# A change to a kernel

A Trainium2 kernel in Tile. Each change is traced through the code before it is run; then its result is given, and at the end why.

## The inputs

From the reference program:

~~~python
D_MODEL = 1024
BATCH = 1
SEQ = 512
DEPTH = 1
HEAD_DIM = 64
GDN_HEADS = 6
GDN_CONV = 4
GDN_CHUNK = 64
GDN_WIDTH = GDN_HEADS * HEAD_DIM
NSA_HEADS = 6
NSA_KV_HEADS = 2
NSA_GROUP = NSA_HEADS // NSA_KV_HEADS
NSA_WIDTH = NSA_HEADS * HEAD_DIM
NSA_KV_WIDTH = NSA_KV_HEADS * HEAD_DIM
CMP_LEN = 32
CMP_STRIDE = 16
CMP_HIDDEN = 256
SEL_BLOCK = 64
SEL_TOPK = 16
WINDOW = 512
Q_BLOCK = 128
FORCED_SCORE = 1e4
POOL_WINDOWS = (2, 4, 8, 16)
POOL_GROUP_DIM = 64
POOL_WIDTH = 4 * POOL_GROUP_DIM
D_MIX = GDN_WIDTH + NSA_WIDTH + POOL_WIDTH
IN_SPLITS = (3 * GDN_WIDTH, GDN_WIDTH, GDN_HEADS, GDN_HEADS, NSA_WIDTH, 6 * NSA_KV_WIDTH, 3 * NSA_HEADS, POOL_WIDTH)
D_IN = 3 * GDN_WIDTH + GDN_WIDTH + GDN_HEADS + GDN_HEADS + NSA_WIDTH + 6 * NSA_KV_WIDTH + 3 * NSA_HEADS + POOL_WIDTH
D_FF = 4 * D_MODEL
EPS = 1e-6
kernel_name = "hymba_gdn_nsa_pool_hybrid"
_drawn_inputs = setup_inputs
def setup_inputs(seed: int = 0) -> dict:
    key = jax.random.key(seed)
    keys = jax.random.split(key, 20)
    nrm = lambda k, shape, s: jax.random.normal(k, shape, jnp.float32) * s
    L = DEPTH
    x = nrm(keys[0], (BATCH, SEQ, D_MODEL), 1.0)
    norm_mix = 1.0 + nrm(keys[1], (L, D_MODEL), 0.02)
    w_in = nrm(keys[2], (L, D_MODEL, D_IN), D_MODEL ** -0.5)
    conv_w = nrm(keys[3], (L, GDN_CONV, 3 * GDN_WIDTH), GDN_CONV ** -0.5)
    a_log = jnp.log(jax.random.uniform(keys[4], (L, GDN_HEADS), jnp.float32, 1.0, 16.0))
    dt = jnp.exp(jax.random.uniform(keys[5], (L, GDN_HEADS), jnp.float32, math.log(1e-3), math.log(1e-1)))
    dt_bias = dt + jnp.log(-jnp.expm1(-dt))
    gdn_norm = 1.0 + nrm(keys[6], (L, HEAD_DIM), 0.02)
    nsa_q_norm = 1.0 + nrm(keys[7], (L, HEAD_DIM), 0.02)
    nsa_k_norm = 1.0 + nrm(keys[8], (L, 3, HEAD_DIM), 0.02)
    cmp_pos = nrm(keys[9], (L, 2, CMP_LEN, HEAD_DIM), 0.1)
    cmp_w1 = nrm(keys[10], (L, 2, CMP_LEN * HEAD_DIM, CMP_HIDDEN), (CMP_LEN * HEAD_DIM) ** -0.5)
    cmp_w2 = nrm(keys[11], (L, 2, CMP_HIDDEN, HEAD_DIM), CMP_HIDDEN ** -0.5)
    pool_w = nrm(keys[12], (L, len(POOL_WINDOWS), POOL_GROUP_DIM, POOL_GROUP_DIM), POOL_GROUP_DIM ** -0.5)
    pool_scale = 1.0 + nrm(keys[13], (L, POOL_WIDTH), 0.1)
    w_out = nrm(keys[14], (L, D_MIX, D_MODEL), (2 * DEPTH * D_MIX) ** -0.5)
    norm_ffn = 1.0 + nrm(keys[15], (L, D_MODEL), 0.02)
    w_ffn1 = nrm(keys[16], (L, D_MODEL, D_FF), D_MODEL ** -0.5)
    w_ffn2 = nrm(keys[17], (L, D_FF, D_MODEL), (2 * DEPTH * D_FF) ** -0.5)
    return {"x": x, "norm_mix": norm_mix, "w_in": w_in, "conv_w": conv_w, "a_log": a_log, "dt_bias": dt_bias,
            "gdn_norm": gdn_norm, "nsa_q_norm": nsa_q_norm, "nsa_k_norm": nsa_k_norm, "cmp_pos": cmp_pos,
            "cmp_w1": cmp_w1, "cmp_w2": cmp_w2, "pool_w": pool_w, "pool_scale": pool_scale, "w_out": w_out,
            "norm_ffn": norm_ffn, "w_ffn1": w_ffn1, "w_ffn2": w_ffn2}
def setup_inputs(seed=0):
    import zlib
    import numpy as np
    out = dict(_drawn_inputs(seed))
    spreads = {}
    factors = {'norm_mix': 4.423,
     'gdn_norm': 8.0,
     'nsa_q_norm': 8.0,
     'nsa_k_norm': 8.0,
     'cmp_pos': 11.716,
     'norm_ffn': 12.618,
     'pool_scale': 3.847}
    for name, (base, spread) in spreads.items():
        noise = np.random.default_rng([zlib.crc32(name.encode()), seed]).standard_normal(out[name].shape)
        drawn = base * np.exp(spread * noise) if base else spread * noise
        out[name] = __import__('jax').numpy.asarray(drawn.astype(out[name].dtype))
    for name, factor in factors.items():
        out[name] = (out[name] * factor).astype(out[name].dtype)
    return out
~~~

## The kernel

This version passes the check below. Parts that the changes do not touch are left out, as marked.

~~~python
from contextlib import ExitStack
import concourse.bass as bass
import concourse.tile as tile
from concourse import mybir
from concourse.bass import ts
from concourse.masks import make_identity
from concourse._compat import with_exitstack
F32 = mybir.dt.float32
F32R = mybir.dt.float32r
BF16 = mybir.dt.bfloat16
F16 = mybir.dt.float16
U16 = mybir.dt.uint16
I32 = mybir.dt.int32
AF = mybir.ActivationFunctionType
ALU = mybir.AluOpType
AX = mybir.AxisListType
PSUM = bass.MemoryType.PSUM
P = 128
T = 512
D = 1024
NT = T // P
KC = D // P
DFF = 4096
H = 6
HD = 64
NEG = -1e30
EPS = 1e-6
def f32v(ap):
    return ap.bitcast(F32)
@with_exitstack
def trunk_kernel(ctx, tc, x, norm_mix, w_in, conv_w, a_log, dt_bias, gdn_norm, nsa_q_norm, nsa_k_norm,
                 cmp_pos, cmp_w1, cmp_w2, pool_w, pool_scale, w_out, norm_ffn, w_ffn1, w_ffn2, out):
    nc = tc.nc
    V, S, G, PE, SY = nc.vector, nc.scalar, nc.gpsimd, nc.tensor, nc.sync
    def pool(name, bufs, side="left", space=None, reuse="tile"):
        kw = {} if space is None else {"space": space}
        return tc.tile_pool(name=name, bufs=bufs, side=side, reuse_waits=reuse, **kw)
    cst = ctx.enter_context(pool("cst", 1))
    sml = ctx.enter_context(pool("sml", 2))
    bank = ctx.enter_context(pool("bank", 1, space=PSUM))
    _n = [0]
    def nm(s):
        _n[0] += 1
        return f"{s}{_n[0]}"
    def banks(*ids):
        c = [0]
        def get():
            b_ = ids[c[0] % len(ids)]
            c[0] += 1
            return bank.tile([P, 512], F32, tag=f"b{b_}", name=nm("ps"))
        return get
# ... lines 52 to 55 left out
    def ctile(shape, dt, name):
        return cst.tile(shape, dt, tag=name, name=name)
    r2 = ctx.enter_context(pool("r2", 1))
    N2 = 25
    def t2(shape, name, dt=F32):
        return r2.tile(shape, dt, tag="t", name=nm(name), bufs=N2)
# ... lines 62 to 65 left out
    xin = xes.enter_context(pool("xin", 1, side="right"))
    ident = ctile([P, P], F32, "ident")
    make_identity(nc, ident)
    identb = ctile([P, P], BF16, "identb")
    rcp = ctile([P, 16], F32, "rcp")
    G.iota(rcp, [[1, 16]], base=1, channel_multiplier=0, allow_small_or_imprecise_dtypes=True)
    V.reciprocal(rcp, rcp)
    def bc(ap, name, n, tmp=True):
        t = xin.tile([P, n], F32, tag=name, name=name) if tmp else ctile([P, n], F32, name)
        SY.dma_start(t, ap.partition_broadcast(P))
        return t
    def rsqrt(y, a, n, p=P):
        V.tensor_single_scalar(y.bitcast(I32), a.bitcast(I32), 1, ALU.logical_shift_right)
        V.tensor_scalar(y.bitcast(I32), y.bitcast(I32), -1.0, float(0x5EF759DF - 0x80000000), ALU.mult, ALU.add)
        t = sml.tile([P, n], F32, tag=f"rs{n}", name=nm("rs"))[:p]
        for _ in range(3):
            if n == 1:
                V.scalar_tensor_tensor(t, y, a, y, ALU.mult, ALU.mult)
            else:
                V.tensor_tensor(t, y, y, ALU.mult)
                V.tensor_tensor(t, t, a, ALU.mult)
            V.scalar_tensor_tensor(y, t, -1.5, y, ALU.add, ALU.mult)
    late = []
    def load(parts, pl_=None, tag="", bufs=(1, 1, 4)):
# ... lines 90 to 92 left out
        hi, lo = (pl_.tile([P, nk, n], F32R, tag=t_ + tag, name=nm(t_), bufs=bufs[1]) for t_ in ("hi", "lo"))
        rs = []
        for k in range(0, nk, bufs[2]):
            r = pl_.tile([P, bufs[2], n], F32, tag="raw" + tag, name=nm("raw"), bufs=bufs[0])
            for c0, v in parts:
                late.append(SY.dma_start(r[:, :, c0:c0 + v.shape[-1]],
                                         v[k * P:(k + bufs[2]) * P].rearrange("(k p) n -> p k n", p=P)))
            rs.append((r, slice(k, k + bufs[2])))
        return rs, hi, lo
    def split(rs, hi, lo, e="AG"):
        for r, k in rs:
            {"A": S.copy, "V": V.tensor_copy, "G": G.tensor_copy}[e[0]](hi[:, k], r)
            {"V": V, "G": G}[e[1]].tensor_tensor(lo[:, k], r, f32v(hi[:, k]), ALU.subtract)
        return hi, lo
    def load_half(parts, tag="", bufs=(2, 2, 2), e="AG"):
        return split(*load(parts, tag=tag, bufs=bufs), e)
    def mm3(ps, ah, al, bh, bl, start, stop, **kw):
        PE.matmul(ps, ah, bh, start=start, stop=False, **kw)
        PE.matmul(ps, ah, bl, start=False, stop=False, **kw)
        PE.matmul(ps, al, bh, start=False, stop=stop, **kw)
    def split_rows(dst_h, dst_l, ps):
        S.copy(dst_h, ps)
        V.tensor_tensor(dst_l, ps, f32v(dst_h), ALU.subtract)
    kp = tc.keep_in_program_order
    def norm_sq(i):
        ss = sml.tile([P, 1], F32, tag="ss0", name=nm("ss"))
        sq = xin.tile([P, D], F32, tag="sq", name=nm("sq"))
        kp(S.activation(sq, xw[i], AF.Square, accum_out=ss))
        nr[i] = ss
    def norm_root(i):
        ss = nr[i]
        r, t = (sml.tile([P, 1], F32, tag=t_, name=nm(t_)) for t_ in ("r1", "rs1"))
# ... lines 125 to 135 left out
    def norm_b(i):
        scr = [t2([P, T], "scr") for _ in range(2)]
        for b in range(2):
            kp(V.scalar_tensor_tensor(scr[b], xt[i][b], nr[i][0], gmix[b], ALU.mult, ALU.mult))
        nps[i] = [pg() for _ in range(2)]
        for ps, sc in zip(nps[i], scr):
            for k in range(4):
                t_ = kp(PE.transpose(ps[:, ts(k, P)], sc[:, ts(k, P)], ident))
        return t_
    def norm_c(i):
        for q, ps in enumerate(nps[i]):
            c = slice(4 * q, 4 * q + 4), ts(i, P)
            p3 = ps.rearrange("p (k t) -> p k t", k=4)
            a_ = kp(S.copy(hTh[:, c[0], c[1]], p3))
            v_ = kp(V.tensor_tensor(hTl[:, c[0], c[1]], p3, f32v(hTh[:, c[0], c[1]]), ALU.subtract))
        return a_, v_
    hTh = hTp.tile([P, KC, T], F32R, tag="hTh", name="hTh")
    hTl = hTp.tile([P, KC, T], F32R, tag="hTl", name="hTl")
    win = w_in[0]
    slab_a = ([], [])
    def load_x(i):
        t = xin.tile([P, D], F32, tag=f"x{i}", name=f"x{i}")
        SY.dma_start(t, x[0, ts(i, P), :])
        xw[i] = t
        xt[i] = [t[:, ts(b, T)] for b in range(2)]
    def dma_a(q):
        rows = slice(512 * q, 512 * q + 512)
        return load([(0, win[rows, 1536:1804]), (268, win[rows, 2700:2718])], xin, f"a{q}")
    def hi_a(q):
        rs, hi, lo = ra[q]
        for r, k in rs:
            kp(S.copy(hi[:, k], r))
    def lo_a(q):
        rs, hi, lo = ra[q]
        for r, k in rs:
            kp(V.tensor_tensor(lo[:, k], r, f32v(hi[:, k]), ALU.subtract))
        for k in range(4):
            for c, t_ in enumerate((hi, lo)):
                slab_a[c].append(t_[:, k])
    xt, xw, ra, nr, nps = {}, {}, [], {}, {}
    one1 = xin.tile([1, 1], F32, tag="one1", name="one1")
# ... lines 177 to 179 left out
    grow = xin.tile([1, D], F32, tag="grow", name="grow")
    S.dma_start(grow, norm_mix[0:1, :])
    onep = xin.tile([1, P], F32, tag="onep", name="onep")
    V.memset(onep, 1.0)
    wps = pn()
    gmix = [pp_() for _ in range(2)]
    for n_ in (8, None, 8):
        if n_:
            for _ in range(n_):
                kp(PE.matmul(wps[:, 0:P], ident, ident, start=True, stop=True))
        else:
            for b in range(2):
                kp(PE.matmul(gmix[b], onep, grow[:, ts(b, T)], start=True, stop=True))
    for i in range(2):
        ra.append(dma_a(i))
        load_x(i + 1)
    load_x(3)
    BA = ctile([P, NT, 12], F32, "BA")
    gate = ctile([P, NT, 18], F32, "gate")
    aps = {}
    def proj_a(i, k0, k1):
        if k0 == 0:
            aps[i] = pm()
        ps = aps[i][:, :286]
        for k in range(k0, k1):
            ah, al = hTh[:, k, ts(i, P)], hTl[:, k, ts(i, P)]
            kp(PE.matmul(ps, ah, slab_a[0][k], start=k == 0, stop=False))
            kp(PE.matmul(ps, ah, slab_a[1][k], start=False, stop=False))
            kp(PE.matmul(ps, al, slab_a[0][k], start=False, stop=k == KC - 1))
    def block_mask(name, cond_pattern):
        t = ctile([P, P], F32, name)
        G.memset(t, 1.0)
        step, base, mult = cond_pattern
        G.affine_select(t, t, [[step, P]], ALU.is_ge, 0.0, base=base, channel_multiplier=mult)
        G.memset(t[0:64, 64:128], 0.0)
        G.memset(t[64:128, 0:64], 0.0)
        return t
    G.tensor_copy(identb, ident)
    sgt = block_mask("sgt", (-1, -1, 1))
    sle = block_mask("sle", (1, 0, -1))
    id2 = ctile([P, 64], F32, "id2")
    le64 = ctile([P, 64], F32, "le64")
    lvf = xin.tile([P, 7, 64], F32, tag="lvf", name="lvf")
    lv = ctile([P, 7, 64], U16, "lv")
    id16 = ctile([P, 64], F16, "id16")
    for p in range(2):
        h = slice(64 * p, 64 * p + 64)
        G.tensor_copy(id2[h], ident[h, h])
        G.tensor_copy(le64[h], sle[h, h])
    G.tensor_copy(id16, id2)
# ... lines 230 to 233 left out
    negf = xin.tile([P, P], F32, tag="negf", name="negf")
# ... lines 235 to 242 left out
    ngc = xin.tile([P, NT, 32], F32, tag="ngc", name="ngc")
# ... lines 244 to 250 left out
    G.affine_select(vld, vld, [[0, 1]], ALU.is_ge, 0.0, base=-31, channel_multiplier=1)
# ... lines 252 to 280 left out
    vrow = xin.tile([78, P], F32, tag="vrow", name="vrow")
# ... lines 282 to 286 left out
    ps = pn()
    PE.transpose(ps[:, :78], vrow, ident[:78, :78])
    vT = ctile([P, 78], F32, "vT")
    V.tensor_copy(vT, ps[:, :78])
    cwT = ctile([P, 36], F32, "cwT")
    V.tensor_scalar(cwT, vT[:, 0:36], 0.5, None, ALU.mult)
    qn_b = bc(nsa_q_norm[0], "qn_b", HD)
    kn_b = bc(nsa_k_norm[0].rearrange("a d -> (a d)"), "kn_b", 3 * HD)
# ... lines 295 to 300 left out
    gnh = ctile([P, HD], F32, "gnh")
    V.tensor_scalar(gnh, gn_b, 0.5, None, ALU.mult)
    for m in range(6):
        n = 1 << m
# ... lines 305 to 317 left out
        G.affine_select(v, v, [[2, 32], [0, 1]], ALU.is_ge, 0.0, base=0, channel_multiplier=-1)
    G.tensor_copy(lv, lvf)
    consts.close()
    yTh, yTl = [None] * KC, [None] * KC
    def y_tiles(cs):
        for c in cs:
            yTh[c], yTl[c] = t2([P, T], f"yTh{c}", F32R), t2([P, T], f"yTl{c}", F32R)
# ... lines 325 to 328 left out
    VC = ctile([96, 2, HD], F32, "VC")
    KCT = ctile([P, 2, 64], F32R, "KCT")
    kr = gdp.tile([P, NT, H, HD], F32, tag="kr", name="kr")
    qr = gdp.tile([P, NT, H, HD], F32, tag="qr", name="qr")
    vb = gdp.tile([P, NT, H, HD], F32, tag="vb", name="vb")
    zt = gdp.tile([P, NT, H, HD], F32, tag="zt", name="zt")
    def heads(ap, n):
        return ap.rearrange("p (h d) -> p h d", h=n)
    for i in range(NT):
        ps = aps[i]
# ... lines 339 to 345 left out
    def chunks(parts):
        for q in range(2):
            nsl[0] += 1
            hi, lo = load_half([(c0, v[4 * P * q:4 * P * q + 4 * P]) for c0, v in parts], e="AV")
            yield [(4 * q + k, hi[:, k], lo[:, k]) for k in range(4)]
    def proj_tok(parts, done):
        pss = [pm() for _ in range(2)]
        for ws in chunks(parts):
            for b, ps in enumerate(pss):
                for k, wh, wl in ws:
                    for i in range(2):
                        for n_, (a_, w_) in enumerate(((hTh, wh), (hTh, wl), (hTl, wh))):
                            PE.matmul(ps[:, ts(i, 256)], a_[:, k, ts(2 * b + i, P)], w_,
                                      start=(k == 0 and n_ == 0 and i == 0),
                                      stop=(k == KC - 1 and n_ == 2 and i == 1), skip_group_check=True)
                    yield 0.64
        done([ps.rearrange("p (i n) -> p i n", i=2) for ps in pss])
    def proj_feat(cols, done):
        pss = [pm() for _ in cols]
        for ws in chunks([(P * f, win[:, c:c + P]) for f, c in enumerate(cols)]
                         if len(cols) == 1 or cols[1] != cols[0] + P else [(0, win[:, cols[0]:cols[0] + 2 * P])]):
            for f, ps in enumerate(pss):
                for k, wh, wl in ws:
                    mm3(ps, wh[:, ts(f, P)], wl[:, ts(f, P)], hTh[:, k], hTl[:, k], k == 0, k == KC - 1)
                    yield 0.64
        yield from done(pss)
    Fs = {}
    def windows(pss):
        for a, ps in enumerate(pss):
            for kv in range(2):
                F = t2([P, 528], f"F{a}{kv}")
                G.memset(F[:, 504:528], 0.0)
                src = ps[64 * kv:64 * kv + 64]
                S.copy(F[0:64, 0:512], src)
                S.copy(F[64:128, 0:511], src[:, 1:512])
                Fs[a, kv] = F
        yield 0
    sp = ctile([P, NT, 12], F32, "sp")
    sp_e = ctile([P, NT, 12], F32, "sp_e")
    sp_u = ctile([P, NT, 12], F32, "sp_u")
    V.tensor_scalar(BA[:, :, 0:6], BA[:, :, 0:6], -1.0, None, ALU.mult)
    V.tensor_tensor(BA[:, :, 6:12], BA[:, :, 6:12], dt_b.unsqueeze(1).to_broadcast([P, NT, H]), ALU.add)
    V.scalar_tensor_tensor(sp_e, BA, -1.0, BA, ALU.mult, ALU.min)
    S.activation(sp_e, sp_e, AF.Exp)
    V.tensor_scalar(sp_u, sp_e, 1.0, None, ALU.add)
    S.activation(sp, sp_u, AF.Ln)
    V.tensor_scalar(sp_u, sp_u, -1.0, None, ALU.add)
    V.tensor_tensor(sp_e, sp_e, sp_u, ALU.subtract)
    V.tensor_tensor(sp, sp, sp_e, ALU.add)
    V.scalar_tensor_tensor(sp, BA, 0.0, sp, ALU.max, ALU.add)
    sbt = ctile([P, NT, H], F32, "sbt")
    S.activation(sbt, sp[:, :, 0:6], AF.Exp, scale=-0.5)
# ... lines 398 to 403 left out
    for n_, m_ in enumerate((sle, sgt, blk1)):
        PE.matmul(gsc[:, 24 * n_:24 * n_ + 24], m_, g2, start=True, stop=True)
    egc = ctile([P, 3, NT, H], F32, "egc")
    S.activation(egc.rearrange("p a i h -> p (a i h)"), gsc[:, 0:72], AF.Exp)
    ssk = ctile([P, NT, H], F32, "ssk")
    ssq = ctile([P, NT, H], F32, "ssq")
    def conv(kind, j, ps):
        t0 = {"q": 0, "k": 3, "v": 6}[kind] + j
        acc = t2([P, T], "acc")
        S.activation(acc, ps, AF.Copy, scale=cwT[:, 27 + t0:28 + t0])
# ... lines 414 to 418 left out
        V.scalar_tensor_tensor(acc, th, 1.0, acc, ALU.add, ALU.mult)
        tp = pn()
        for i in range(NT):
            PE.transpose(tp[:, ts(i, P)], acc[:, ts(i, P)], ident)
        t4 = tp.rearrange("p (i h d) -> p i h d", i=NT, h=2)
        hs = slice(2 * j, 2 * j + 2)
        if kind == "v":
# ... lines 426 to 428 left out
        S.copy(dst[:, :, hs, :], t4)
        S.activation(th, tp, AF.Square)
        V.tensor_reduce(ss[:, :, hs], th.rearrange("p (i h d) -> p i h d", i=NT, h=2), AX.X, ALU.add)
    def unit_norm(kind):
        ss, dst = (ssk, kr) if kind == "k" else (ssq, qr)
        V.tensor_scalar(ss, ss, 0.5, 0.5 * EPS, ALU.mult, ALU.add)
        rs = ctile([P, NT, H], F32, f"rs{kind}")
        rsqrt(rs.rearrange("p i h -> p (i h)"), ss.rearrange("p i h -> p (i h)"), 24)
        if kind == "k":
            V.tensor_tensor(rs, rs, sbt, ALU.mult)
        else:
            V.tensor_scalar(rs, rs, 0.125, None, ALU.mult)
        for i in range(NT):
            V.tensor_tensor(dst[:, i], dst[:, i], rs[:, i].unsqueeze(2).to_broadcast([P, H, HD]), ALU.mult)
    def prep_heads(src, kg, qn, dst):
        n = len(dst)
        X = [t2([P, 4, P], "X") for _ in range(NT)]
        for b in range(2):
            scr = t2([P, 2, 4, HD], "qks")
            s_ = scr[:, :, 0:n]
            ss = sml.tile([P, 2, n], F32, tag=f"ssp{n}", name=nm("ss"))
            r = sml.tile([P, 2, n], F32, tag=f"rp{n}", name=nm("r"))
# ... lines 451 to 454 left out
            if qn:
                V.tensor_scalar(r[:, :, 0:qn], r[:, :, 0:qn], 0.125, None, ALU.mult)
            V.tensor_tensor(s_, src[b], r.unsqueeze(3).to_broadcast([P, 2, n, HD]), ALU.mult)
            if qn < n:
# ... lines 459 to 465 left out
        for h, x0 in enumerate(dst):
            ps = pn()
            for i in range(NT):
                PE.transpose(ps[:, ts(i, P)], X[i][:, h, :], ident)
            XT[x0] = t2([P, T], "XT", F32R)
            if h < qn:
# ... lines 472 to 478 left out
    def flatten(a):
        f = [t2([P, 4, P], "fs", F32R) for _ in range(4)]
        for kv in range(2):
            fp = t2([P, 16, 32], "fp")
            v = Fs[a, kv].rearrange("p (n t) -> p n t", t=16)
            for hf in range(2):
                w = v[:, hf:hf + 32, :].rearrange("p n (j c) -> p j n c", c=2)[:, :, :, 0]
                V.tensor_tensor(fp[:, 8 * hf:8 * hf + 8], w,
                                vT[:, 38 + 16 * a + 8 * hf:46 + 16 * a + 8 * hf].unsqueeze(2).to_broadcast([P, 8, 32]),
                                ALU.add)
            for q in range(4):
# ... lines 490 to 494 left out
    def compress_half(a, q):
# ... lines 496 to 508 left out
        w2 = cmp_.tile([P, 2, HD], F32, tag="w2", name=nm("w2"))
        S.dma_start(w2, cmp_w2[0, a].rearrange("(m p) d -> p m d", p=P))
        hid = cmp_.tile([P, 256], F32, tag="hid", name=nm("hid"))
        S.copy(hid, acc[:, 0:256])
        hp_ = acc[:, 256:384]
        for m in range(2):
            PE.matmul(hp_[:, ts(m, 64)], hid[:, ts(m, P)], id2, start=True, stop=True)
        hh = cmp_.tile([P, 128], F32, tag="hh", name=nm("hh"))
        ht = cmp_.tile([P, 128], F32, tag="ht", name=nm("ht"))
# ... lines 518 to 520 left out
        if a == 0:
# ... lines 522 to 524 left out
            kcs = cmp_.tile([64, HD], F32, tag="kcs", name=nm("kcs"))
            ss = sml.tile([P, 1], F32, tag="ss1", name=nm("ss"))
            r = sml.tile([P, 1], F32, tag="r1", name=nm("r"))
# ... lines 528 to 531 left out
            kx = cmp_.tile([64, 2, P], F32, tag="hid", name=nm("kx"))
# ... lines 533 to 537 left out
            for b in range(2):
                PE.transpose(kq[:, ts(b, 64)], kx[:, b, :], ident[:64, :64])
            S.copy(KCT.rearrange("p k (b n) -> p b k n", b=2), kq[:, 0:128].rearrange("p (b k n) -> p b k n", b=2, k=2))
        else:
# ... lines 542 to 548 left out
    PW = ctile([P, 2, P], F32, "PW")
# ... lines 550 to 553 left out
    def pooling(f, ps):
        A = t2([P, 528], "pA")
        M = t2([P, T], "pM")
# ... lines 557 to 573 left out
        pp = pn()
        PE.matmul(pp, PW[:, f, :], M, start=True, stop=True)
        sc = vT[:, 36 + f:37 + f]
        S.activation(yTh[6 + f], pp, AF.Copy, scale=sc)
        V.scalar_tensor_tensor(yTl[6 + f], pp, sc, f32v(yTh[6 + f]), ALU.mult, ALU.subtract)
    def gate_z(c0, ps, src):
        for b in range(2):
            n = src[b].shape[-1]
            t = t2([P, 2, 256], "zs")[:, :, :n]
            S.activation(t, src[b], AF.Tanh, scale=0.5)
            zo = zt[:, 2 * b:2 * b + 2].rearrange("p i h d -> p i (h d)")[:, :, c0:c0 + n]
            V.scalar_tensor_tensor(zo, t, 1.0, src[b], ALU.add, ALU.mult)
            for i in range(2 * b, 2 * b + 2):
                z3 = zt[:, i, c0 // HD:(c0 + n) // HD, :]
                G.tensor_tensor(z3, z3, gnh.unsqueeze(1).to_broadcast([P, n // HD, HD]), ALU.mult)
    def vcopy(b0, pss):
        for b in range(2):
            if b not in Vt:
                Vt[b] = t2([P, 2, 4, HD], "Vt")
            S.copy(Vt[b][:, :, b0:b0 + 2, :], pss[b][:, :, 0:128].rearrange("p i (k d) -> p i k d", k=2))
    def conv_slab(cols):
        fs = {"q": 0, "k": 384, "v": 768, "u": 2718}
        def done(pss):
            for (kind, j), ps in zip(cols, pss):
                if kind == "u":
                    pooling(j, ps)
                else:
                    conv(kind, j, ps)
                    if kind != "v" and j == 2:
                        unit_norm(kind)
                yield 0.5
        yield from proj_feat([fs[k] + P * j for k, j in cols], done)
# ... lines 606 to 608 left out
    GB = dict(kT=2, D1=2, LT=4, QK=4, qdT=4, tmp=3, gls=2, vn=2, S=3, L16=4)
    for a in range(2):
        GB.update({f"X{a}": 1, f"IX{a}": 1, f"TT1{a}": 1, f"T{a}": 4, f"R{a}": 2})
    def bch(r):
        return r.unsqueeze(2).to_broadcast([P, H, HD])
    def bs(m):
        return m.unsqueeze(1).to_broadcast([P, 6, 64])
    def w1t(shape, name, tag=None, dt=F32):
        tag = tag or name
        pl_ = gs if tag in ("LT", "QK", "qdT", "gls", "vn", "S", "tmp") else gt
        return pl_.tile(shape, dt, tag=tag, name=nm(name), bufs=GB[tag])
    def hcol(s_):
        return 2 * (s_ % 3) + s_ // 3
    def v6(ps):
        return ps[:, 0:384].rearrange("p (s c) -> p s c", s=6)
    def head_T(src):
        ps = pp_()
        for j in range(3):
            PE.transpose(ps[:, ts(j, P)], src[:, 2 * j:2 * j + 2, :].rearrange("p a d -> p (a d)"), ident)
        return ps[:, 0:384].rearrange("p (j a t) -> p j a t", j=3, a=2)
    def decayed(dst, kT, qT, dec):
        for hp in range(2):
            kk = pp_()
            for j in range(3):
                for p in range(2):
                    PE.matmul(kk[halves[p], ts(j, 64)], kT[halves[hp], j, p], qT[halves[hp], j, p], start=True, stop=True)
            yield 0.3
            ss = slice(3 * hp, 3 * hp + 3)
            V.tensor_tensor(dst[:, ss], kk[:, 0:192].rearrange("p (s c) -> p s c", s=3), dec[:, ss], ALU.mult)
    def gdn_prep_k(i):
# ... lines 639 to 643 left out
        de = pp_()
        PE.matmul(de[:, 0:384], sgt, gU.rearrange("p a j c -> p (a j c)"), start=True, stop=False, skip_group_check=True)
        PE.matmul(de[:, 0:384], identb, bs(nm64), start=False, stop=True, skip_group_check=True)
        yield 0.9
        D1, LT = w1t([P, 6, 64], "D1"), w1t([P, 6, 64], "LT")
# ... lines 649 to 655 left out
        L16 = w1t([P, 6, 64], "L16", "L16", F16)
        V.tensor_scalar(L16, LT, -1.0, None, ALU.mult)
        grp[i] = dict(kT=kT, D1=D1, LT=LT, L16=L16)
        have.add(("k", i))
# ... lines 660 to 679 left out
    def sysmm(pb, lhsT, rhs):
        ps = pb()
        for s_ in range(6):
            for p in range(2):
                PE.matmul(ps[halves[p], ts(s_, 64)], lhsT(halves[p], s_), rhs(halves[p], s_), start=True, stop=True)
        return v6(ps)
    def at(t):
        return lambda h, s_: t[h, s_]
    WI = [[gt.tile([P, 6, 64], F16, tag=f"W{a}{m}", name=f"W{a}{m}") for m in range(7)] for a in range(2)]
# ... lines 689 to 692 left out
    def gdn_solve(i):
        d = grp[i]
        LT = d["LT"]
        ln = i % 2
        pb = (pga, pgb)[ln]
        def tl(name, tag, dt=F32):
            return w1t([P, 6, 64], name, f"{tag}{ln}", dt)
        T16, TT16 = WI[ln][0], WI[ln][6]
        V.copy_predicated(TT16, bs(lv[:, 6]), d["L16"])
        for m in range(6):
            W = WI[ln][m]
# ... lines 704 to 714 left out
        X, IX = tl("X", "X"), tl("IX", "IX")
        def residual():
            V.tensor_tensor(IX, bs(id2), X, ALU.subtract)
            r = tl("R", "R", F16)
            V.tensor_tensor(r, IX, sysmm(pb, lambda h, s_: LT[h, s_], at(X)), ALU.subtract)
            return r
# ... lines 721 to 739 left out
    def gdn_step(t, St):
        sides = []
        for a in range(2):
            if 0 <= t - a < 2 * NT:
                i, p = divmod(t - a, 2)
                sides.append((grp[i], i, halves[p], halves[1 - p], 3 * a, slice(a, H, 2)))
        rows, nrows = (slice(0, P), slice(0, P)) if len(sides) == 2 else sides[0][2:4]
        ps = ps_()
        p3 = ps[:, 0:384].rearrange("p (a s c) -> p a s c", a=2, s=3)
        for j in range(3):
            for d, i, h, nh, s0, hs in sides:
                PE.matmul(ps[h, ts(j, HD)], d["TT"][h, s0 + j], vb[h, i, hcol(s0 + j)], start=(j == 0), stop=False,
                          skip_group_check=True)
        for j in range(3):
            for d, i, h, nh, s0, hs in sides:
                PE.matmul(ps[h, ts(j, HD)], kr[h, i, s0 + j], St[h, j], start=False, stop=(j == 2),
                          skip_group_check=True)
        yield 0.4
        vn = w1t([P, 3, HD], "vn")
        V.tensor_copy(vn[rows], p3[rows, 0])
        Sn = St
        if t < 2 * NT:
# ... lines 762 to 765 left out
            for j in range(3):
                for d, i, h, nh, s0, hs in sides:
                    PE.matmul(ps[nh, 192 + HD * j:192 + HD * j + HD], qr[h, i, hcol(s0 + j)], vn[h, j], start=True, stop=True)
            if t == 0:
                V.memset(Sn[sides[0][2]], 0.0)
            V.tensor_tensor(Sn[nrows], p3[nrows, 1], gls[nrows], ALU.add)
            yield 0.2
        for a_ in range(2):
            for j in range(3):
                for d, i, h, nh, s0, hs in sides:
                    PE.matmul(ps[h, ts(j, HD)], (d["qdT"][h, s0 // 3, j], d["QK"][h, s0 + j])[a_],
                              (St[h, j], vn[h, j])[a_], start=(j == 0 and a_ == 0), stop=(j == 2 and a_ == 1),
                              skip_group_check=True)
        for d, i, h, nh, s0, hs in sides:
            S.copy(vb[h, i, hs], p3[h, 0])
        yield 0.4
        return Sn
    def gdn_out(i):
        o = vb[:, i]
        sq = w1t([P, H, HD], "sq", "tmp")
        ss = sml.tile([P, H], F32, tag="ss6", name=nm("ss"))
        r = sml.tile([P, H], F32, tag="r6", name=nm("r"))
# ... lines 788 to 793 left out
        ps = go()
        for j in range(3):
            PE.transpose(ps[:, ts(j, P)], o[:, 2 * j:2 * j + 2].rearrange("p a d -> p (a d)"), ident)
        for j in range(3):
            split_rows(yTh[j][:, ts(i, P)], yTl[j][:, ts(i, P)], ps[:, ts(j, P)])
    def now(gen):
        for _ in gen:
            pass
    def side_by_side(*tracks):
        tracks = [[0.0, n, g] for n, g in tracks]
        while tracks:
            blocked = set()
            while True:
                if len(blocked) == len(tracks):
                    blocked.clear()
                t = min((t for t in tracks if id(t) not in blocked), key=lambda t: t[0] / t[1])
                c = next(t[2], None)
                if c is None:
                    tracks.remove(t)
                    break
# ... lines 814 to 817 left out
    def tok4(ps, n):
        return [p_.rearrange("p i (h d) -> p i h d", h=n) for p_ in ps]
    def slabs():
# ... lines 821 to 828 left out
        yield from conv_slab((("u", 1),))
        prep_heads([zt[:, 2 * b:2 * b + 2, 0:4] for b in range(2)], None, 4, (0, 1, 2, 3))
        yield from proj_tok([(0, win[:, 1804:1932]), (128, win[:, 2188:2316])],
                            lambda ps: prep_heads(tok4(ps, 4), 1, 2, (4, 5, 6, 8)))
        def kw(ps):
            vcopy(0, ps)
            prep_heads([p_[:, :, 128:256].rearrange("p i (h d) -> p i h d", h=2) for p_ in ps], 2, 0, (10, 12))
        yield from proj_tok([(0, win[:, 2316:2572])], kw)
        def vw(ps):
            vcopy(2, ps)
            gate_z(0, ps, [p_[:, :, 128:256] for p_ in ps])
# ... lines 840 to 842 left out
    def until(*names):
        while not have.issuperset(names):
            yield -1
    def in_turn(gens):
        gens = list(gens)
        while gens:
            for g_ in list(gens):
                c = next(g_, None)
                if c is None:
                    gens.remove(g_)
                else:
                    yield c
    def solves():
        for i in range(2):
            yield from gdn_prep_k(i)
        for ab in ((0, 1), (2, 3)):
            yield from until(*(("k", i) for i in ab))
            yield from in_turn(gdn_solve(i) for i in ab)
            have.add(ab)
    def preps():
        yield from until("q")
        for i in range(4):
            if i == 2:
                yield from gdn_prep_k(2)
                yield from gdn_prep_k(3)
            yield from gdn_prep_q(i)
    def scans():
        yield from until("v")
        St = w1t([P, 3, HD], "S")
        V.memset(St, 0.0)
        for t in range(2 * NT + 1):
            yield from until((0, 1) if t < 4 else (2, 3))
            if t == 4:
                y_tiles((0, 1, 2))
            St = yield from gdn_step(t, St)
    def compress():
        yield from until("F")
        for a in range(2):
            for q in range(2):
                yield from compress_half(a, q)
    for c_ in ((("k", 0), ("k", 1)), (("k", 2), ("q", 0))):
        now(conv_slab(c_))
    first.close()
    slabs2 = late[-1]
    flat = []
    side_by_side((90, solves()), (100, preps()), (102.0, slabs()), (10, compress()), (80, scans()))
    for i in range(NT):
        gdn_out(i)
    rgt0.close()
    gte.close()
    x2p = ctx.enter_context(pool("x2p", 1, side="right"))
    x2 = [x2p.tile([P, D], F32, tag=f"x2{i}", name=f"x2{i}") for i in range(NT)]
    wr = ctx.enter_context(pool("wr", 2, side="right"))
    nwe = ExitStack()
    nw = nwe.enter_context(pool("nw", 2, side="right"))
    wop = [nwe.enter_context(pool(f"wo{n}", n, side="right")) for n in (4, 6)]
    gd.close()
    fe = ExitStack()
    wq = fe.enter_context(pool("wq", 2))
    pn, pt_, pa = banks(0, 1), banks(2, 6), banks(7)
    def cmp_probs(kv):
        s3 = nw.tile([P, 12, 32], F32, tag="s3", bufs=1, name=nm("s3"))
        for i0 in range(0, 12, 6):
            sc = pn()
            for n_ in range(i0, i0 + 6):
                PE.matmul(sc[:, ts(n_ - i0, 64)], XT[3 * kv + n_ // 4][:, ts(n_ % 4, P)], KCT[:, kv], start=(n_ == i0),
                          stop=(n_ == i0 + 5), skip_group_check=True)
            sv = sc[:, 0:384].rearrange("p (s b n) -> p b s n", b=2, n=32)
            V.tensor_tensor(s3[:, i0:i0 + 6], sv[:, 0], ngcb3.rearrange("p (s n) -> p s n", n=32)[:, i0:i0 + 6], ALU.add)
            V.tensor_tensor(s3[:, i0:i0 + 6], sv[:, 1], s3[:, i0:i0 + 6], ALU.add)
        mx = sml.tile([P, 12], F32, tag="mx12", name=nm("mx"))
        sm = sml.tile([P, 12], F32, tag="sm12", name=nm("sm"))
        pc = nw.tile([P, NT, 3, 32], F32, tag="pc", bufs=1, name=nm("pc"))
        V.tensor_reduce(mx, s3, AX.X, ALU.max)
        pv = pc.rearrange("p i g n -> p g i n")
        for gg in range(3):
            V.tensor_tensor(pv[:, gg], s3[:, 4 * gg:4 * gg + 4], mx[:, 4 * gg:4 * gg + 4].unsqueeze(2).to_broadcast([P, 4, 32]),
                            ALU.subtract)
        S.activation(pc, pc, AF.Exp)
        V.tensor_reduce(sm, pc.rearrange("p i g n -> p (i g) n"), AX.X, ALU.add)
        V.reciprocal(sm, sm)
        s2 = sm.rearrange("p (i g) -> p i g", g=3)
        V.tensor_tensor(s2, s2, gate.rearrange("p i (h c) -> p i h c", c=3)[:, :, 3 * kv:3 * kv + 3, 0], ALU.mult)
        V.tensor_tensor(sm[:, 0:3], sm[:, 0:3], vld.to_broadcast([P, 3]), ALU.mult)
        V.tensor_tensor(pc.rearrange("p i g n -> p (i g) n"), pc.rearrange("p i g n -> p (i g) n"),
                        sm.unsqueeze(2).to_broadcast([P, 12, 32]), ALU.mult)
        tp = pt_()
        for i in range(NT):
            PE.transpose(tp[0:96, ts(i, P)], pc[:, i].rearrange("p g n -> p (g n)"), ident)
        pt = nw.tile([96, T], F32, tag=f"pcT{kv}", bufs=1, name=nm("pcT"))
        S.copy(pt, tp[0:96])
        return pt
    BLKS = ([(0, i) for i in range(4)], [(1, i) for i in range(1, 4)] + [(3, 3)], [(2, 2), (2, 3)])
    def probs(h, br, out):
        kv = h // 3
        kb = 6 + 4 * br + 2 * kv
        sm = sml.tile([P, NT], F32, tag="sm4", bufs=4, name=nm("sm"))
        for i in range(NT):
            n = (i + 1) * P
            sc = pn()
            PE.matmul(sc[:, 0:n], XT[h][:, ts(i, P)], XT[kb][:, 0:n], start=True, stop=False)
            PE.matmul(sc[:, 0:n], XT[h][:, ts(i, P)], XT[kb + 1][:, 0:n], start=False, stop=False)
            PE.matmul(sc[:, n - P:n], identb, negb, start=False, stop=True)
            mx = sml.tile([P, 1], F32, tag="mx", bufs=4, name=nm("mx"))
            V.tensor_reduce(mx, sc[:, 0:n], AX.X, ALU.max, negate=True)
            p_ = nw.tile([P, n], F32, tag=f"P{i}", name=nm("P"))
            S.activation(p_, sc[:, 0:n], AF.Exp, bias=mx, accum_out=sm[:, i:i + 1])
            out.append(p_)
            yield 0.11 * (i + 1)
        V.reciprocal(sm, sm)
        V.tensor_tensor(sm, sm, gate[:, :, 3 * h + 1 + br], ALU.mult)
        for i in range(NT):
            if i == 3:
                S.mul(out[i], out[i], sm[:, i:i + 1])
            else:
                V.tensor_scalar(out[i], out[i], sm[:, i:i + 1], None, ALU.mult)
    def values(acc, h, br, Ps):
        a = h % 2
        for b, blks in enumerate(BLKS):
            n = len(blks) * P
            tp = pt_()
            for c, (k, i) in enumerate(blks):
                PE.transpose(tp[:, ts(c, P)], Ps[i][:, ts(k, P)], ident)
            pt = nw.tile([P, n], F32, tag=f"pt{b}", name=nm("pt"))
            if b == 1:
                V.tensor_copy(pt, tp[:, :n])
            else:
                S.copy(pt, tp[:, :n])
            yield 0.4
            c = 0
            while c < len(blks):
                k, i = blks[c]
                m = sum(1 for x_ in blks if x_[0] == k)
                PE.matmul(acc[halves[a], i * P:(i + m) * P], Vt[k // 2][:, k % 2, 2 * br + h // 3, :],
                          pt[:, c * P:(c + m) * P], start=False, stop=(br == 1 and k == 2), skip_group_check=True)
                c += m
            yield 0.4
    def attentions():
        last = iter(())
        for pr in range(3):
            hd = (2 * pr, 2 * pr + 1)
            for h in hd:
                if h % 3 == 0:
                    pcT[h // 3] = cmp_probs(h // 3)
            acc = pa()
            for br in range(2):
                for h in hd:
                    Ps = []
                    yield from in_turn((probs(h, br, Ps), last))
                    if br == 0 and h == hd[0]:
                        for a, h_ in enumerate(hd):
                            r = slice(32 * (h_ % 3), 32 * (h_ % 3) + 32)
                            PE.matmul(acc[halves[a]], VC[r, h_ // 3], pcT[h_ // 3][r], start=True, stop=False,
                                      skip_group_check=True)
                    last = values(acc, h, br, Ps)
                    if br == 1 and h == hd[1]:
                        last = finish(last, pr, acc)
        yield from last
    def finish(gen, pr, acc):
        yield from gen
        y_tiles((3 + pr,))
        split_rows(yTh[3 + pr], yTl[3 + pr], acc)
        have.add(("y", 3 + pr))
    pcT = {}
    wo = {}
    def load_w(pl_, view, tag, e):
        n, m = view.shape[1:]
        hi, lo = (pl_.tile([P, n, m], F32R, tag=tag if tag == "wo" else t_ + tag, name=nm(t_ + tag)) for t_ in ("h", "l"))
        for k in range(0, n, 1024 // m):
            k = slice(k, k + 1024 // m)
            r = wr.tile([P, 1024 // m, m], F32, tag="raw", name=nm("raw"))
            SY.dma_start(r, view[:, k])
            split([(r, k)], hi, lo, e)
        return hi, lo
    def load_wo(*cs):
        for c in cs:
            wo[c] = load_w(wop[c < 4], w_out[0, ts(c, P), :].unsqueeze(1), "wo", "AV")
    w1s = []
    PASS = [(6,7),(0,1,2),(3,4,5)]
    def load_w1(q):
        return load_w(wq, w_ffn1[0, :, 256 * q:256 * q + 256].rearrange("(k p) n -> p k n", p=P), "w1", "AV")
    po = banks(4, 5), banks(4, 5, 6)
    def out_tile(cl, i, hf):
        cs = slice(512 * hf, 512 * hf + 512)
        ps = po[cl[-1] < 6]()
        for n_, c in enumerate(cl):
            mm3(ps, yTh[c][:, ts(i, P)], yTl[c][:, ts(i, P)], wo[c][0][:, 0, cs], wo[c][1][:, 0, cs],
                n_ == 0, n_ == len(cl) - 1)
        V.tensor_tensor(x2[i][:, cs], ps, x2[i][:, cs], ALU.add)
    def out_part(cl, hf):
        for i in range(NT):
            out_tile(cl, i, hf)
            yield 0.64 * len(cl)
    def out_gdn():
        for cl in PASS[:-1]:
            load_wo(*cl)
            if cl is PASS[0]:
                for i in range(NT):
                    SY.dma_start(x2[i], x[0, ts(i, P), :])
            yield from until(*(("y", c) for c in cl if 2 < c < 6))
            for hf in range(2):
                yield from out_part(cl, hf)
        load_wo(*PASS[-1])
        w1s.extend(load_w1(q) for q in range(2))
    side_by_side((60, attentions()), (60, out_gdn()))
    pt_, pm = banks(0, 1), banks(2, 3, 7)
    h2h = [t2([P, T], "h2h", F32R) for _ in range(KC)]
    h2l = [t2([P, T], "h2l", F32R) for _ in range(KC)]
    def x2_norm(i):
        sq = nw.tile([P, D], F32, tag="sq", bufs=1, name=nm("sq"))
        ss, r, t = (sml.tile([P, 1], F32, tag=t_, name=nm(t_)) for t_ in ("ssx", "rx", "tx"))
        S.activation(sq, x2[i], AF.Square, accum_out=ss)
        V.tensor_scalar(ss, ss, 0.5 / D, 0.5 * EPS, ALU.mult, ALU.add)
        V.tensor_single_scalar(r.bitcast(I32), ss.bitcast(I32), 1, ALU.logical_shift_right)
        V.tensor_scalar(r.bitcast(I32), r.bitcast(I32), -1.0, float(0x5EF759DF - 0x80000000), ALU.mult, ALU.add)
        for _ in range(3):
            (V if i == NT - 1 else G).tensor_scalar(t, r, r, ss, ALU.mult, ALU.mult)
            (V if i == NT - 1 else G).tensor_scalar(r, t, -1.5, r, ALU.add, ALU.mult)
        dg = nw.tile([P, P], F32, tag="dg", name=nm("dg"))
        V.tensor_scalar(dg, ident, r, None, ALU.mult)
        return dg
    def x2_T(i, dg):
        for hf in range(2):
            tp = pt_()
            for k in range(4):
                PE.matmul(tp[:, ts(k, P)], x2[i][:, ts(4 * hf + k, P)], dg, start=True, stop=True)
            ks = [(k, vT[:, 70 + k:71 + k], tp[:, ts(k % 4, P)]) for k in range(4 * hf, 4 * hf + 4)]
            for k, gk, t_ in ks:
                S.activation(h2h[k][:, ts(i, P)], t_, AF.Copy, scale=gk)
            for k, gk, t_ in ks:
                V.scalar_tensor_tensor(h2l[k][:, ts(i, P)], t_, gk, f32v(h2h[k][:, ts(i, P)]), ALU.mult, ALU.subtract)
    dg = None
    for i in range(NT):
        for hf in range(2):
            out_tile(PASS[-1], i, hf)
        if i:
            x2_T(i - 1, dg)
        dg = x2_norm(i)
    x2_T(NT - 1, dg)
    nwe.close()
    gp = fe.enter_context(pool("gp", 1, side="right"))
    NE = 8
    FE = DFF // NE // P
    NP = FE // 2
    def ffn1(ps, w, f, tok):
        for k in range(KC):
            mm3(ps[:, tok], w[0][:, k, ts(f, P)], w[1][:, k, ts(f, P)], h2h[k][:, tok], h2l[k][:, tok],
                k == 0, k == KC - 1)
    def b_parts(src):
        hi, lo = (gp.tile([P, NP, T], F32R, tag=t_, name=nm(t_), bufs=6) for t_ in ("bh", "bl"))
        S.copy(hi, src)
        V.tensor_tensor(lo, src, f32v(hi), ALU.subtract)
        return hi, lo
    def a_parts(n, src):
        hi, lo = (t2([P, NP, 256], t_, F32R) if (n, t_) in IN_R2 else gp.tile([P, NP, 256], F32R, tag=f"{t_}{n}",
                                                                                name=nm(t_)) for t_ in ("ah", "al"))
        S.copy(hi, src)
        G.tensor_tensor(lo, src, f32v(hi), ALU.subtract)
        return hi, lo
    IN_R2 = [(n, "ah") for n in range(1, 8)] + [(n, "al") for n in (1, 2)]
    def w2_parts(e):
        raw = [gp.tile([P, NP, D], F32, tag=f"w2r{a}", name=nm("w2r")) for a in range(2)]
        for q in range(NP):
            for a in range(2):
                c = (e * FE + 2 * q + a) * P
                SY.dma_start(raw[a][:, q], w_ffn2[0, c:c + P, :])
        (b11, b12), (b21, b22) = ([r[:, :, ts(d, T)] for d in range(2)] for r in raw)
        t1 = gp.tile([P, NP, T], F32, tag="t1", name=nm("t1"))
        B = {}
        B[1] = b_parts(b11)
        B[2] = b_parts(b21)
        V.tensor_tensor(t1, b12, b11, ALU.subtract)
        B[5] = b_parts(t1)
        V.tensor_tensor(t1, b22, t1, ALU.subtract)
        B[6] = b_parts(t1)
        V.tensor_tensor(b21, b21, t1, ALU.subtract)
        B[3] = b_parts(b22)
        V.tensor_tensor(b12, b22, b12, ALU.subtract)
        B[7] = b_parts(b12)
        B[4] = b_parts(b21)
        return B
    tok = [slice(0, 256), slice(256, 512)]
    acc = {}
    for e in range(NE):
        gF = gp.tile([P, NP, 2, T], F32, tag="gF", name=nm("gF"))
        fl = []
        for q in range(e * NP, (e + 1) * NP):
            w = w1s.pop(0) if w1s else load_w1(q)
            fl += [(w, 0), (w, 1)]
        def relu2(ps, n):
            o = gF[:, n // 2, n % 2]
            S.activation(o, ps, AF.Relu)
            S.activation(o, o, AF.Square)
        n0 = 0
        if e == 0:
            pss = [pm() for _ in range(3)]
            for t_ in tok:
                for ps, (w, f) in zip(pss, fl):
                    ffn1(ps, w, f, t_)
            for n0, ps in enumerate(pss):
                relu2(ps, n0)
            n0 = 3
            pm = banks(4, 5)
        for n in range(n0, FE):
            ps = pm()
            ffn1(ps, *fl[n], slice(0, T))
            relu2(ps, n)
        B = w2_parts(e)
        (a11, a12), (a21, a22) = ([gF[:, :, f, t_] for f in range(2)] for t_ in tok)
        A = {}
        s1, s2, s4, s3 = (gp.tile([P, NP, 256], F32, tag="gS", name=nm("gS"), bufs=3) for _ in range(4))
        for n, t_ in ((1, a11), (2, a12)):
            A[n] = a_parts(n, t_)
        V.tensor_tensor(s1, a21, a22, ALU.add)
        A[5] = a_parts(5, s1)
        V.tensor_tensor(s2, s1, a11, ALU.subtract)
        A[6] = a_parts(6, s2)
        V.tensor_tensor(s4, a12, s2, ALU.subtract)
        A[3] = a_parts(3, s4)
        V.tensor_tensor(s3, a11, a21, ALU.subtract)
        A[7] = a_parts(7, s3)
        A[4] = a_parts(4, a22)
        X, Y, Z = (0, 1), (2, 3), (6, 7)
        for n, bk, first, outs in ((1, X, True, ((0, 0),)), (2, Z, True, ((0, 0),)), (5, Y, True, ((1, 1),)), (6, X, False, ((0, 1),)),
                                   (3, Y, False, ((0, 1),)), (7, X, False, ((1, 1),)), (4, X, False, ((1, 0),))):
            if first:
                for t_ in range(2):
                    acc[bk, t_] = bank.tile([P, 512], F32, tag=f"b{bk[t_]}", name=nm("ps"))
            for q in range(NP):
                for t_ in range(2):
                    c = ts(t_, P)
                    mm3(acc[bk, t_], A[n][0][:, q, c], A[n][1][:, q, c], B[n][0][:, q], B[n][1][:, q],
                        first and q == 0, q == NP - 1, skip_group_check=True)
            for th, d in outs:
                for t_ in range(2):
                    i, cs = 2 * th + t_, slice(512 * d, 512 * d + 512)
                    V.tensor_tensor(x2[i][:, cs], acc[bk, t_], x2[i][:, cs], ALU.add)
                    if e == NE - 1 and n in (2, 3, 7, 4):
                        SY.dma_start(out[0, ts(i, P), cs], x2[i][:, cs])
    fe.close()
_INS = ["x", "norm_mix", "w_in", "conv_w", "a_log", "dt_bias", "gdn_norm", "nsa_q_norm", "nsa_k_norm", "cmp_pos",
        "cmp_w1", "cmp_w2", "pool_w", "pool_scale", "w_out", "norm_ffn", "w_ffn1", "w_ffn2"]
_OUTS = [((1, 512, 1024), "float32")]
def kernel(**inputs):
    import numpy as _np
    import concourse.bacc as _bacc
    import concourse.tile as _tile
    from concourse import mybir as _mybir
    from concourse.bass_utils import run_bass_kernel_spmd as _run
    nc = _bacc.Bacc("TRN2", target_bir_lowering=False, num_devices=1, dynamic_dma_scratch_size=2048)
    arrays, args = {}, []
    for name in _INS:
        a = _np.ascontiguousarray(inputs[name])
        arrays[f"in_{name}_dram"] = a
        args.append(nc.dram_tensor(f"in_{name}_dram", a.shape, _mybir.dt.from_np(a.dtype), kind="ExternalInput").ap())
    for i, (shape, dtype) in enumerate(_OUTS):
        dt = _mybir.dt.from_np(_np.dtype(dtype))
        args.append(nc.dram_tensor(f"out_{i}_dram", shape, dt, kind="ExternalOutput").ap())
    with _tile.TileContext(nc, schedule_with_timeline_sim=True) as tc:
        trunk_kernel(tc, *args)
    r = _run(nc, [arrays], core_ids=[0])
    return r.results[0]["out_0_dram"]
~~~

## The check

Each version is built for the chip and then run in the instruction-level simulator with its race detector on. The run must end, and the outputs must be finite and agree with the reference within bounds. A version can fail by a data race, a semaphore race, a deadlock, NaN or inf, wrong values, a read of memory that it has not written, or a refusal by the build. The simulator fills memory that was never written with NaN and refuses most reads of bytes that still belong to an earlier tile. Tile gives a tile its slot at its first write; tiles of one tag take their slots in the order in which the code first writes them, while other ready work may be reordered; a deadlock over slots is found when the kernel is built.

## Change 1, to the kernel above

~~~diff
--- before.py
+++ after.py
@@ -1060,25 +1060,30 @@
             (V if i == NT - 1 else G).tensor_scalar(r, t, -1.5, r, ALU.add, ALU.mult)
         dg = nw.tile([P, P], F32, tag="dg", name=nm("dg"))
         V.tensor_scalar(dg, ident, r, None, ALU.mult)
-        return dg
-    def x2_T(i, dg):
+        PE.matmul(rps[:, ts(i, P)], ones, dg, start=True, stop=True)
+        S.copy(rows[:, ts(i, P)], rps[:, ts(i, P)])
+    def x2_T(i):
         for hf in range(2):
             tp = pt_()
             for k in range(4):
-                PE.matmul(tp[:, ts(k, P)], x2[i][:, ts(4 * hf + k, P)], dg, start=True, stop=True)
+                PE.transpose(tp[:, ts(k, P)], x2[i][:, ts(4 * hf + k, P)], ident)
             ks = [(k, vT[:, 70 + k:71 + k], tp[:, ts(k % 4, P)]) for k in range(4 * hf, 4 * hf + 4)]
             for k, gk, t_ in ks:
                 S.activation(h2h[k][:, ts(i, P)], t_, AF.Copy, scale=gk)
             for k, gk, t_ in ks:
                 V.scalar_tensor_tensor(h2l[k][:, ts(i, P)], t_, gk, f32v(h2h[k][:, ts(i, P)]), ALU.mult, ALU.subtract)
-    dg = None
+    ones = nw.tile([P, P], F32, tag="ones", bufs=1, name="ones")
+    G.memset(ones, 1.0)
+    rows = x2p.tile([P, T], F32, tag="rows", name="rows")
+    rps = bank.tile([P, 512], F32, tag="b6", name=nm("ps"))
     for i in range(NT):
         for hf in range(2):
             out_tile(PASS[-1], i, hf)
         if i:
-            x2_T(i - 1, dg)
-        dg = x2_norm(i)
-    x2_T(NT - 1, dg)
+            x2_T(i - 1)
+            x2_norm(i - 1)
+    x2_T(NT - 1)
+    x2_norm(NT - 1)
     nwe.close()
     gp = fe.enter_context(pool("gp", 1, side="right"))
     NE = 8
@@ -1131,7 +1136,7 @@
             fl += [(w, 0), (w, 1)]
         def relu2(ps, n):
             o = gF[:, n // 2, n % 2]
-            S.activation(o, ps, AF.Relu)
+            V.scalar_tensor_tensor(o, ps, 0.0, rows, ALU.max, ALU.mult)
             S.activation(o, o, AF.Square)
         n0 = 0
         if e == 0:
~~~

### Trace

1. The diff, in order.
 - `x2_norm(i)` no longer returns `dg`. It adds `PE.matmul(rps[:, ts(i, P)], ones, dg)` and an `S.copy` from `rps` to `rows`.
 - `x2_T` drops `dg`. Its four matmuls per half become `PE.transpose` with `ident`, in the same `pt_` banks 0 and 1.
 - New tiles: `ones` ([P, P], `nw`, bufs 1), `rows` ([P, 512], `x2p`) and `rps` (PSUM, tag `b6`, pool `bank`, bufs 1).
 - The loop now calls `x2_T(i - 1)`, then `x2_norm(i - 1)`, with both for tile 3 after the loop.
 - `relu2` replaces the ScalarE `Relu` by `V.scalar_tensor_tensor(o, ps, 0.0, rows, ALU.max, ALU.mult)`.

2. Arithmetic of the new scheme. `dg` is diag(r), with r the per-token root factor on partitions. With `ones` as stationary operand, `ones.T @ dg` gives r[t] in column t on every partition. FFN1's output has features on partitions and tokens on columns, so `rows[p, t]` meets `ps[p, t]`. The change computes max(z, 0)·r, then squares it. Since r is positive, this equals relu(z·r)². The gain `gk` is still applied in `x2_T`. In `e == 0`, `relu2` still reads a full 512-column `ps`, after both `tok` halves. The algebra closes.

3. Scale of r. `ss = ss*0.5/D + 0.5*EPS`, and the iteration `t = r*r*ss; r = (t-1.5)*r` is repeated three times. Each trip flips the sign if r starts positive: at a root, r²·ss = 0.5 and the factor is -1. Does three trips leave r negative? The integer step multiplies by -1 and adds `0x5EF759DF - 0x80000000`. The added constant carries the sign bit, so the starting r is negative. Three flips give positive r. That matches the previous use, where `dg` had to carry a positive factor. The relu identity holds.

4. Operand legality. `scalar_tensor_tensor` has one PSUM input (`ps`) and one SBUF input (`rows`), with SBUF output. The Trainium skill's page "PSUM — Partial Sum Buffer" allows at most one tensor input from PSUM for VectorE, so this is legal. `ones`, `dg` and `ident` are F32 in SBUF, and outputs of the new PE operations go to PSUM F32 tiles. The transposes are in the same form as in `cmp_probs`. Nothing is refused here.

5. First-write coverage. `G.memset(ones, 1.0)` precedes the first matmul reading it. `rows` is filled in four strips, 0-127 up to 384-511, by `x2_norm(0..3)`, all before any `relu2` in code. `ones` and `dg` die with `nwe.close()`, after their last use. `rows` sits in `x2p`, which lives on.

6. Space. The additions are `rows`, 2 KiB, and `ones`, 512 B. In the FFN phase, `gp` has bh 24, bl 24, w2r 16, t1 4, gF 8, gS 6 and al3 to al7 10, which is 92 KiB. With x2 16, wr 8, wq 32 and r2 25·2112 = 52,800 B, this is about 199.6 KiB before `cst` and `sml`. Some constant tiles are in left-out lines, so the full total cannot be formed. Growth is 2 KiB there, and no refusal follows from the printed lines.

7. Bank 6. The question is who else takes tag `b6` while `rps` is live. `po = banks(4, 5), banks(4, 5, 6)` and `out_tile` uses `po[cl[-1] < 6]`. For PASS (6,7), 7 < 6 is False, giving banks (4, 5). For (0,1,2) and (3,4,5) the test is True, giving `banks(4, 5, 6)`. So the final loop rotates through bank 6.

8. Count the calls of `po[1]`. `out_gdn` runs `PASS[:-1]`; the part for (0,1,2) makes 2 halves × 4 tiles = 8 calls, numbers 0 to 7. The final loop makes calls 8 to 15:
 - i=0: call 8, 8 % 3 = 2, bank 6; call 9, bank 4.
 - i=1: call 10, bank 5; call 11, bank 6.
 - i=2: call 12, bank 4; call 13, bank 5.
 - i=3: call 14, bank 6; call 15, bank 4.

9. Place `rps` among the `b6` tiles. A slot is taken at the first write. The first write of `rps` is in `x2_norm(0)`, at trip i=1, after calls 8 and 11. Those two tiles precede it: each is read by the `V.tensor_tensor` that adds into `x2`, then freed, and neither needs `rps`. So `rps` can take the slot at trip 1.
 Middle trip i=2: calls 12 and 13 use banks 4 and 5, then `x2_norm(1)` writes `rps[:, 128:256]`. No conflict.
 Last trip i=3, hf=0: call 14 asks for a new `b6` tile. The pool has bufs 1, so `rps` must first be released.

10. When is `rps` released? A release depends on all accessors of the tile. The last are the matmul and `S.copy` of `x2_norm(3)`, after the loop. That matmul reads `dg` for tile 3, made from `ss`, which `S.activation(sq, x2[3], AF.Square, accum_out=ss)` computes over all 1024 columns of `x2[3]`. Columns 0 to 511 of `x2[3]` get their final value from `V.tensor_tensor(x2[3][:, 0:512], ps, ...)`, where `ps` is call 14's tile.
 The cycle is: call 14's first matmul waits for the release of `rps`; the release waits for `x2_norm(3)`; `x2_norm(3)` waits for `x2[3]`; `x2[3]` waits for call 14.

11. Can reordering break it? Could call 14's tile be written before `rps`? Tiles of one tag are first written in code order, and `rps` is written first at trip 1. Even if the order of the `tile()` calls counted, `rps` would precede call 8 and the same dependence on x2 would close. `x2_norm(3)` reads data that the blocked tile must supply, so no ordering of ready work helps. Bufs is 1, so there is no second slot. The cycle stands.

12. Remaining places. `pt_` on banks 0 and 1 and `pm` on 2, 3 and 7 do not touch bank 6. Later, `Z = (6, 7)` reuses `b6`, after `rps` would be finished. `dg` has two buffers, each consumed by its own matmul, so it adds no cycle. The left-out lines of `norm_root`, `load` and the others do not bear on this.

13. Weighing. The arithmetic, operands and coverage hold. The only fault found is the slot cycle on tag `b6`, present on every schedule and met at build, before any value can be computed. The forecast is a deadlock over slots.

Verdict before the run: it deadlocks (chance of passing: 4 in 100).

### Result

The version deadlocked.

~~~text
DeadlockException: Deadlock detected!
Tile hw11081_6211 (needed by I-6215, InstTensorCopy from kernel.py::104) is waiting for a slot of tag 'hw1' of pool 'wq' (bufs=2); all of that tag's slots are held by hw1891_5268, hw1895_5278.
Tile raw1087_6223 (needed by I-6224, InstDMACopy from kernel.py::1014) is waiting for a slot of tag 'raw' of pool 'wr' (bufs=2); all of that tag's slots are held by raw1083_6213, raw1084_6217.
Tile ps1018_5734 (needed by I-5735, InstMatmult from kernel.py::110) is waiting for a slot of tag 'b6' of pool 'bank' (bufs=1); all of that tag's slots are held by ps997_5579.
If the tiles on a line above must be live at the same time, raise bufs= for their tag or give some of them another tag.
  line 1206, in kernel: with _tile.TileContext(nc, schedule_with_timeline_sim=True) as tc:
~~~

## Trying a fix

Step 10 found this cycle. In the message's third line, ps1018_5734, tag b6, is call 14's tile, and ps997_5579 is rps, held until x2_norm(3). The hw1 and raw lines are later weight loads queued behind it. The repair gives rps a bank that the final out_tile calls never request.

~~~diff
--- before.py
+++ after.py
@@ -1076,5 +1076,5 @@
     G.memset(ones, 1.0)
     rows = x2p.tile([P, T], F32, tag="rows", name="rows")
-    rps = bank.tile([P, 512], F32, tag="b6", name=nm("ps"))
+    rps = bank.tile([P, 512], F32, tag="b7", name=nm("ps"))
     for i in range(NT):
         for hf in range(2):
~~~

Bank 7's last attention accumulator is read by split_rows, which never needs rps. The next b7 tile is the third in pss at e == 0; it waits only for x2_norm(3), whose inputs use banks 4, 5 and 6. So the tag order has no cycle. The arithmetic was already traced as sound. The remaining risk is space: rows adds 2 KiB to about 197.6 KiB before cst and sml, whose full total is not printed. Chance of passing: 88 in 100.

The patched version passed the check.

The run confirms that `rps` in `b7` removes the deadlock and that the whole kernel fits and agrees, though not on a chip. The patch cures the fault and gives up an overlap: `pss`'s third tile must wait for `x2_norm(3)`. The try's "waits only for x2_norm(3)" holds for that tile's slot alone: its matmuls also wait for `h2h` and weights. "about 197.6 KiB" is wrong: step 6's 199.6 excludes `rows`, which makes 201.6. No other place needs mending.

## Why change 1 failed

The deciding rule is that a tile's release depends on all of its accessors. A one-buffer tag therefore cannot serve a later tile whose data the earlier tile's last access needs. Before the change, `x2_norm` used no PSUM and `dg` went straight into the matmuls of `x2_T`, in banks 0 and 1. No bank 6 tile stayed live across the `out_tile` calls, so each bank 6 tile could be freed by its own add into `x2`.

On a chip. The build stops while the instructions are being ordered, so no program exists and nothing reaches a chip.

The trace in hindsight. The forecast was right. Step 8 decided it by counting the rotation to bank 6 at call 14, and step 10 closed the loop through `x2[3]`. Step 11's question whether reordering could break the cycle is settled by that step's own argument, and the failing run agrees with it. Step 6 left the space total unformed because of left-out lines; the patched version, which keeps `rows` and `ones`, passed, which settles that for the check, as well as the algebra and operand legality of steps 2 to 4. The trace did not foresee the hw1 and raw lines.

To carry over. When a change keeps tiles live that fill all the slots of a tag, in any pool, find the tiles of that tag that are first written before the held tiles' last accesses. Where the tags rotate, as in these bank lists, count the rotation by hand. Then check whether every held tile's last access needs such a later tile, through its data or through work that waits behind it.
